# A change to a kernel

A Trainium2 kernel in raw Bass for eight cores. Each change is traced through the code before it is run; then its result is given, and at the end why.

## The inputs

From the reference program:

~~~python
D_MODEL = 1024
BATCH = 16
SEQ = 4096
DEPTH = 1
GRID_W = 64
CTX_LEN = 256
POOL_WIDTH = 512
POOL_WINDOWS = (2, 4, 8, 16)
POOL_GROUPS = len(POOL_WINDOWS)
POOL_GC = POOL_WIDTH // POOL_GROUPS
N_HEADS = 16
N_KV_HEADS = 4
GROUP = N_HEADS // N_KV_HEADS
HEAD_DIM = 64
ATTN_WIDTH = N_HEADS * HEAD_DIM
KV_WIDTH = N_KV_HEADS * HEAD_DIM
WINDOW = 128
Q_BLOCK = 128
ROPE_BASE = 10000.0
ROPE_AXIS_DIM = HEAD_DIM // 2
EPS = 1e-6
NEG_INF = -1e30
SPLITS = (POOL_WIDTH, POOL_WIDTH, ATTN_WIDTH, KV_WIDTH, KV_WIDTH, ATTN_WIDTH, 2 * D_MODEL)
IN_WIDTH = POOL_WIDTH * 2 + ATTN_WIDTH * 2 + KV_WIDTH * 2 + 2 * D_MODEL
K_OFF = 2 * POOL_WIDTH + ATTN_WIDTH
V_OFF = K_OFF + KV_WIDTH
kernel_name = "hybrid_pool_window_gqa_dit_block"
def setup_inputs(seed: int = 0) -> dict:
    key = jax.random.key(seed)
    ks = jax.random.split(key, 16)
    f32 = jnp.float32
    nrm = lambda k, shp, s: jax.random.normal(k, shp, f32) * s
    return {
        "x": nrm(ks[0], (BATCH, SEQ, D_MODEL), 1.0),
        "c": nrm(ks[1], (BATCH, D_MODEL), 1.0),
        "ctx": nrm(ks[2], (BATCH, CTX_LEN, D_MODEL), 1.0),
        "c_ctx": nrm(ks[3], (D_MODEL,), 1.0),
        "w_mod": nrm(ks[4], (DEPTH, D_MODEL, 3 * D_MODEL), 0.5 * D_MODEL ** -0.5),
        "b_mod": nrm(ks[5], (DEPTH, 3 * D_MODEL), 0.02),
        "norm_pre_g": 1.0 + nrm(ks[6], (DEPTH, D_MODEL), 0.05),
        "norm_post_g": 1.0 + nrm(ks[7], (DEPTH, D_MODEL), 0.05),
        "w_in": nrm(ks[8], (DEPTH, D_MODEL, IN_WIDTH), D_MODEL ** -0.5),
        "pool_w": nrm(ks[9], (DEPTH, POOL_GROUPS, POOL_GC, POOL_GC), POOL_GC ** -0.5),
        "pool_scale": 0.5 + nrm(ks[10], (DEPTH, POOL_WIDTH), 0.1),
        "sink": nrm(ks[11], (DEPTH, N_HEADS), 0.5),
        "w_branch_a": nrm(ks[12], (DEPTH, POOL_WIDTH, D_MODEL), POOL_WIDTH ** -0.5),
        "w_branch_b": nrm(ks[13], (DEPTH, ATTN_WIDTH, D_MODEL), ATTN_WIDTH ** -0.5),
        "w_out": nrm(ks[14], (DEPTH, D_MODEL, D_MODEL), D_MODEL ** -0.5),
    }
~~~

## The kernel

This version passes the check below. Parts that the changes do not touch are left out, as marked.

~~~python
import numpy as np
from contextlib import ExitStack
import concourse.bass as bass
import concourse.mybir as mybir
from concourse.ap import AP
from concourse.bass_utils import run_bass_kernel_spmd
F32 = mybir.dt.float32
BF16 = mybir.dt.bfloat16
AF = mybir.ActivationFunctionType
ALU = mybir.AluOpType
D = 1024
NCORES = 8
BPC = 2
# ... lines 14 to 26 left out
class Tracker:
# ... lines 28 to 33 left out
    def _need(self, eng, ev, waits):
# ... lines 35 to 44 left out
    def _apply_waits(self, eng, waits):
# ... lines 46 to 54 left out
    def emit(self, eng, fn, reads=(), writes=(), inc=True, dma_sem=None):
# ... lines 56 to 61 left out
        for b in reads:
            self._need(eng, b.last_w, waits)
            if b.excl:
                for r in b.readers:
                    if r[0] != eng:
                        self._need(eng, r, waits)
        for b in writes:
            self._need(eng, b.last_w, waits)
            for r in b.readers:
                self._need(eng, r, waits)
        self._apply_waits(eng, waits)
        if dma_sem is not None:
# ... lines 74 to 89 left out
        self.ops[eng].append((sorted(waits.items()), fn, incspec))
        return ev
    def barrier(self):
        allv = dict(self.count)
        for eng in ENGINES:
            waits = {}
            for key, val in allv.items():
                if val > 0 and self.known[eng].get(key, 0) < val:
                    if eng == "pe" and key == "pe":
                        continue
                    waits[key] = val
            self._apply_waits(eng, waits)
            if waits:
                self.ops[eng].append((sorted(waits.items()), None, None))
    def final_wait(self, eng, keys):
        waits = {k: self.count[k] for k in keys if self.count.get(k, 0) > 0}
        self._apply_waits(eng, waits)
        self.ops[eng].append((sorted(waits.items()), None, None))
    def replay_engine(self, eng, eobj, sems):
        for waits, fn, incspec in self.ops[eng]:
# ... lines 110 to 145 left out
    return np.concatenate([mid.reshape(128, 512), edge.reshape(128, 128)], axis=1).astype(np.float32)
def build_program(L, STOP=0):
    NT = L // 128
    nc = bass.Bass("TRN2", target_bir_lowering=False)
    def din(name, shape):
        return nc.dram_tensor(name, list(shape), F32, kind="ExternalInput").ap()
# ... lines 152 to 168 stand in the diff
    band_d = din("band", [128, 640])
    y_d = nc.dram_tensor("y", [BPC, L, D], F32, kind="ExternalOutput").ap()
    ggs_d = nc.dram_tensor("gg_scr", [BPC, D], F32, kind="ExternalOutput").ap()
    tr = Tracker()
    E = tr.emit
    es = ExitStack()
    semkeys = list(ENGINES)
    def pstep(t):
        return t[:].ap[0][0]
    def view(t, off, dims):
        a = t[:]
        return AP(a.tensor, a.offset + off, [[a.ap[0][0], 128]] + [list(d) for d in dims])
    def pview(t, p0, pn, off, dims):
        a = t[p0:p0 + pn]
        return AP(a.tensor, a.offset + off, [[a.ap[0][0], pn]] + [list(d) for d in dims])
# ... lines 184 to 195 stand in the diff
        sh = sb("sh", [128, 32], F32)
        gg = sb("gg", [128, D], F32)
        esink = sb("esink", [128, 16], F32)
# ... lines 199 to 201 left out
        pball = es.enter_context(nc.psum_tensor("pball", [128, NPB * 512], F32))
# ... lines 203 to 208 left out
        def next_bank():
            j = min((q for q in range(NPB) if q not in busy), key=lambda q: pbuf[q].touch)
            claim([j])
            return pball[:, j * 512:(j + 1) * 512], pbuf[j]
# ... lines 213 to 216 left out
        def hold_pair():
            j, bufs = next_pair()
# ... lines 219 to 222 left out
        def pbv(j, off, dims):
            return view(pball, j * 512 + off, dims)
        B = {}
        def bf(name):
            if name not in B:
                B[name] = Buf(name)
            return B[name]
        dma_sems = []
        def dsem(name):
            if name not in dma_sems:
                dma_sems.append(name)
            return name
        E("pool", lambda e: e.memset(mh[:], -0.5), writes=[bf("mh")])
# ... lines 236 to 361 stand in the diff
        yb = sb("yb", [128, D], BF16)
        krot = sb("krot", [128, 256], BF16)
        rt1 = sb("rt1", [128, 512], F32)
        rt2 = sb("rt2", [128, 512], F32)
        qT = sb("qT", [128, 8, 128], BF16)
# ... lines 367 to 384 stand in the diff
        c_eps1 = float(D * EPS)
        c_eps2 = float(D * 16.0 * EPS)
        work = []
        for b in range(BPC):
            for t in range(2):
                work.append(("ctx", b, t))
# ... lines 391 to 407 stand in the diff
            xt = xs_[k % NX]
            xb = bf(f"xt{k % NX}")
            E("act", lambda e: e.activation(out=xsb[:], in_=xt[:], func=AF.Square, accum_out=small[:, 0:1]),
              reads=[xb], writes=[bf("xsb"), bf("ss")])
            E("dve", lambda e: e.tensor_scalar_add(out=small[:, 1:2], in0=small[:, 0:1], scalar1=c_eps1), reads=[bf("ss")], writes=[bf("ssb")])
            E("pool", lambda e: e.tensor_tensor(out=small[:, 2:3], in0=small[:, 1:2], in1=mh[:], op=ALU.pow),
              reads=[bf("ssb"), bf("mh")], writes=[bf("rstd")])
        def norm_scale(k):
            if k >= NW:
                return
            xt = xs_[k % NX]
            E("act", lambda e: e.activation(out=xsb[:], in_=xt[:], func=AF.Copy, scale=small[:, 2:3]),
              reads=[bf(f"xt{k % NX}"), bf("rstd")], writes=[bf("xsb")])
        def turn(name, out, src, reads, writes):
            E("sp", lambda e: e.dma_start_transpose(out=out, in_=src), reads=reads, writes=writes, dma_sem=dsem("t_" + name))
        def norm_T(k):
            if k >= NW:
                return
            h3 = k % 3
            turn(f"x{h3}", hT[h3][:], xsb[:], [bf("xsb")], [bf(f"hT{h3}_{c}") for c in range(8)])
        def modulate(k):
            if k >= NW:
                return
            h3 = k % 3
            j = 2 if work[k][0] == "ctx" else work[k][1]
            for c in range(8):
# ... lines 434 to 459 stand in the diff
        def v_copy(pb, pbb, dst, dbuf):
            E("act", lambda e: e.activation(out=dst, in_=AP(pb.tensor, pb.offset + 256, [pb.ap[0], [64, 4], [1, 64]]), func=AF.Copy),
# ... lines 462 to 469 stand in the diff
            turn(f"k{ring}", kT[ring][:], krot[:], [bf("krot")], [bf(f"kT{ring}")])
        def do_xa(k):
            ring = k % NR
# ... lines 473 to 485 stand in the diff
        pt_next = [0]
        late_out = []
        def attend(k):
            _, b, i = work[k]
            ring, rprev, rnext = k % NR, (k - 1) % NR, (k + 1) % NR
            slot = k % NX
            h3 = k % 3
# ... lines 493 to 501 left out
            def qk(*which):
                todo = [(p, name) for p, name in which if name in blocks]
                got = []
                for p, name in todo:
                    kt, kb, koff, kpitch, _, _, _, _ = blocks[name]
# ... lines 507 to 525 left out
            def pv(p):
                j, bufs = hold_pair()
                names = list(held[p])
                for par in range(2):
                    for r in range(4):
                        for ti, name in enumerate(names):
                            _, _, _, _, vt, vb, voff, _ = blocks[name]
# ... lines 533 to 544 left out
                E("pool", lambda e: e.tensor_tensor(out=view(Gbr, 0, [[256, 2], [64, 4], [1, 64]]), in0=view(Gb, p * 512, [[64, 2], [128, 4], [1, 64]]),
                                                    in1=view(small, d0 + 8, [[4, 2], [1, 4], [0, 64]]), op=ALU.mult),
                  reads=[bf(f"Gb{p}"), bf(f"rec{p}")], writes=[bf("Gbr")])
                def fin():
                    release(j)
                    E("dve", lambda e: e.tensor_tensor(out=view(yb, p * 512, [[64, 2], [128, 4], [1, 64]]), in0=pbv(j, 0, [[512, 2], [128, 4], [1, 64]]),
# ... lines 551 to 579 stand in the diff
                for g in range(4):
                    def mm(rs, c0, c1, boff, start, stop, g=g):
                        E("pe", lambda e: e.matmul(out=pb[:, g * 128 + c0:g * 128 + c1], lhsT=xa[rs][:, g * 128:(g + 1) * 128],
                                                   rhs=band[:, boff:boff + c1 - c0], start=start, stop=stop),
# ... lines 584 to 592 left out
                        mm(ring, 0, 128, mid, True, False)
                    if i > 0:
# ... lines 595 to 607 stand in the diff
                pa, pab = next_bank()
                for c4 in range(4):
                    cd = rd * 4 + c4
                    for c in range(4):
# ... lines 612 to 631 stand in the diff
                j, bufs = hold_pair()
# ... lines 633 to 641 stand in the diff
                E("pool", lambda e: e.tensor_tensor(out=small[:, 6:7], in0=small[:, 5:6], in1=mh[:], op=ALU.pow),
                  reads=[bf("ss2s"), bf("mh")], writes=[bf("r2")])
                def fin():
                    release(j)
                    for nb in range(2):
# ... lines 647 to 650 left out
                        E("pool", lambda e, nb=nb, sc_=sc_: e.tensor_tensor(out=xs_[slot][:, nb * 512:(nb + 1) * 512], in0=xs_[slot][:, nb * 512:(nb + 1) * 512],
                                                                           in1=sc_[:], op=ALU.add),
                          reads=[scb, bf(f"xt{slot}")], writes=[bf(f"xt{slot}")])
                    E("sp", lambda e: e.dma_start(out=y_d[b, i * 128:(i + 1) * 128, :], in_=xs_[slot][:]), reads=[bf(f"xt{slot}")],
                      writes=[bf(f"xt{slot}")], dma_sem=dsem(f"d_y{slot}"))
# ... lines 656 to 740 stand in the diff
            attend(k)
        tr.final_wait("sp", [k for k in dma_sems if k.startswith("d_y")])
        print("sbuf remaining", nc.sbuf_bytes_remaining, {e: len(tr.ops[e]) for e in ENGINES})
        sems = {}
        for k in list(ENGINES) + dma_sems:
            sems[k] = es.enter_context(nc.semaphore(k))
        with nc.Block() as block:
            @block.sync
            def _(e):
                tr.replay_engine("sp", e, sems)
            @block.scalar
            def _(e):
                tr.replay_engine("act", e, sems)
            @block.vector
            def _(e):
                tr.replay_engine("dve", e, sems)
            @block.gpsimd
            def _(e):
                tr.replay_engine("pool", e, sems)
            @block.tensor
            def _(e):
                tr.replay_engine("pe", e, sems)
    return nc
def _prep_shared(w_mod, b_mod, norm_pre_g, norm_post_g, w_in, pool_w, pool_scale, sink, w_branch_a, w_branch_b, w_out, L):
# ... lines 765 to 767 left out
    colperm = (hp[:, None] * 64 + np.arange(64)[None, :]).reshape(-1)
    xa_c = w_in[:, 0:512]
    ga_c = w_in[:, 512:1024]
    q_c = w_in[:, 1024:2048][:, colperm]
    k_c = w_in[:, 2048:2304]
# ... lines 773 to 793 stand in the diff
        "band": band_tables(),
    }
    return shared
_PROGRAMS = {}
def kernel_impl(x, c, ctx, c_ctx, w_mod, b_mod, norm_pre_g, norm_post_g, w_in, pool_w, pool_scale,
# ... lines 799 to 803 left out
    Bn, L, _ = x.shape
# ... lines 805 to 808 left out
    for core in range(NCORES):
# ... lines 810 to 813 left out
        cT = np.ascontiguousarray(c3.reshape(4, 8, 128).transpose(2, 1, 0).reshape(128, 32))
# ... lines 815 to 827 left out
~~~

## The check

Each version is built for the chip and then run in the instruction-level simulator with its race detector on. The run must end, and the outputs must be finite and agree with the reference within bounds. A version can fail by a data race, a semaphore race, a deadlock, NaN or inf, wrong values, a read of memory that it has not written, or a refusal by the build. The simulator fills memory that was never written with NaN and refuses most reads of bytes that still belong to an earlier tile. The race detector takes semaphore waits and drains, with what follows from them, as order. Queue order serves between TensorE's matmuls and transposes, except in the row-tile case below; on another engine it does not order a compute instruction's write after an earlier compute instruction's read, whatever the distance. It also counts as data races, when nothing orders them, two engines on one PSUM bank and 32-partition quadrant, reads included; two matmuls from different row tiles of one tiling mode into one bank and quadrant; and two Pool instructions in which different Q7 cores both read or both write the same 16 partitions, the cores being counted from each operand's start partition. A wait on an engine's compute instruction covers its earlier compute instructions. Most reads of SBUF or PSUM bytes last written under another tensor's name are refused, padding included.

## Change 1, to the kernel above

~~~diff
--- before.py
+++ after.py
@@ -152,17 +152,10 @@
     x_d = din("x", [BPC, L, D])
     ctx_d = din("ctx", [BPC, CTX, D])
     cT_d = din("cT", [128, 32])
-    wtok_d = din("w_tok", [D, 3072])
-    wfeat_d = din("w_feat", [D, 2560])
-    wa_d = din("w_a", [512, D])
-    wb_d = din("w_b", [D, D])
-    wout_d = din("w_o", [D, D])
+    wall_d = din("w_all", [16, 128, 4096])
     poolw_d = din("pool_w", [128, 512])
-    wmod_d = din("w_mod", [D, 3072])
-    bmodT_d = din("b_modT", [128, 16])
-    bgate_d = din("b_gate", [1, D])
-    gpreT_d = din("g_preT", [128, 8])
-    gpost_d = din("g_post", [1, D])
+    wmod_d = din("w_mod", [6, 128, 4096])
+    cst_d = din("cst", [128, 44])
     pscale_d = din("pool_scale", [1, 512])
     sink_d = din("sink", [1, 16])
     rope_d = din("rope", [NT, 128, 128])
@@ -184,12 +177,10 @@
     with es:
         def sb(name, shape, dt, stack=es):
             return stack.enter_context(nc.sbuf_tensor("s_" + name, list(shape), dt))
-        Wtok = sb("Wtok", [128, 8, 3072], BF16)
-        Wfeat = sb("Wfeat", [128, 8, 2560], BF16)
+        W = sb("W", [128, 11, 8, 512], BF16)
         Wa = sb("Wa", [128, 4, D], BF16)
-        Wb = sb("Wb", [128, 8, D], BF16)
-        Wo = sb("Wo", [128, 8, D], BF16)
-        Wp = sb("Wp", [128, 4, 128], BF16)
+        Wb = sb("Wb", [128, 2, 8, 512], BF16)
+        Wo = sb("Wo", [128, 2, 8, 512], BF16)
         band = sb("band", [128, 640], BF16)
         mh = sb("mh", [128, 1], F32)
         gs = sb("gs", [128, 32], F32)
@@ -236,126 +227,11 @@
         def ld(dst_ap, src_ap, bname):
             s_ = dsem("d_" + bname)
             E("sp", lambda e: e.dma_start(out=dst_ap, in_=src_ap), writes=[bf(bname)], dma_sem=s_)
-        with ExitStack() as ps_:
-            NS = 5
-            stg = [sb(f"stg{i}", [128, 1536], F32, ps_) for i in range(NS)]
-            pscl = sb("pscl", [128, 512], F32, ps_)
-            sinkb = sb("sinkb", [128, 16], F32, ps_)
-            ld(pscl[:], pscale_d.partition_broadcast(128), "pscl")
-            ld(sinkb[:], sink_d.partition_broadcast(128), "sinkb")
-            cast_rr = {"i": 0, "s": 0}
-            def load_cast(dst_ap, src_ap, n, dst_buf, mul_ap=None):
-                si = cast_rr["s"] % NS
-                cast_rr["s"] += 1
-                sbuf_ = bf(f"stg{si}")
-                s_ = dsem(f"d_stg{si}")
-                E("sp", lambda e: e.dma_start(out=stg[si][:, 0:n], in_=src_ap), writes=[sbuf_], dma_sem=s_)
-                if mul_ap is not None:
-                    E("dve", lambda e: e.tensor_tensor(out=dst_ap, in0=stg[si][:, 0:n], in1=mul_ap, op=ALU.mult),
-                      reads=[sbuf_, bf("pscl")], writes=[dst_buf])
-                    return
-                ci = cast_rr["i"] % 2
-                cast_rr["i"] += 1
-                if ci == 0:
-                    E("dve", lambda e: e.tensor_copy(out=dst_ap, in_=stg[si][:, 0:n]), reads=[sbuf_], writes=[dst_buf])
-                else:
-                    E("act", lambda e: e.activation(out=dst_ap, in_=stg[si][:, 0:n], func=AF.Copy), reads=[sbuf_], writes=[dst_buf])
-            for k in range(8):
-                for h in range(2):
-                    load_cast(Wtok[:, k, h * 1536:(h + 1) * 1536], wtok_d[k * 128:(k + 1) * 128, h * 1536:(h + 1) * 1536], 1536, bf("Wtok"))
-            for k in range(8):
-                for h in range(2):
-                    load_cast(Wfeat[:, k, h * 1280:(h + 1) * 1280], wfeat_d[k * 128:(k + 1) * 128, h * 1280:(h + 1) * 1280], 1280, bf("Wfeat"))
-            for k in range(4):
-                load_cast(Wa[:, k, :], wa_d[k * 128:(k + 1) * 128, :], 1024, bf("Wa"))
-            for k in range(8):
-                load_cast(Wb[:, k, :], wb_d[k * 128:(k + 1) * 128, :], 1024, bf("Wb"))
-            for k in range(8):
-                load_cast(Wo[:, k, :], wout_d[k * 128:(k + 1) * 128, :], 1024, bf("Wo"))
-            load_cast(view(Wp, 0, [[1, 512]]), poolw_d, 512, bf("Wp"), mul_ap=pscl[:])
-            load_cast(band[:], band_d, 640, bf("band"))
-            E("act", lambda e: e.activation(out=esink[:], in_=sinkb[:], func=AF.Exp), reads=[bf("sinkb")], writes=[bf("esink")])
-            tr.barrier()
-        with ExitStack() as ps_:
-            wst = [sb(f"wst{i}", [128, 8, 512], F32, ps_) for i in range(2)]
-            cT = sb("cT", [128, 32], F32, ps_)
-            th = sb("th", [128, 32], F32, ps_)
-            sc = sb("sc", [128, 32], F32, ps_)
-            screp = [sb(f"screp{j}", [128, 8, 128], F32, ps_) for j in range(BPC)]
-            mT = sb("mT", [128, 64], F32, ps_)
-            bmodT = sb("bmodT", [128, 16], F32, ps_)
-            gpreT = sb("gpreT", [128, 8], F32, ps_)
-            bgate = sb("bgate", [128, D], F32, ps_)
-            gpost = sb("gpost", [128, D], F32, ps_)
-            gtmp = sb("gtmp", [128, 512], F32, ps_)
-            ggt1 = sb("ggt", [128, D], F32, ps_)
-            ggt = [ggt1, ggt1]
-            ld(cT[:], cT_d, "cT")
-            def load_wmod(blk):
-                wi = blk % 2
-                E("sp", lambda e: e.dma_start(
-                    out=wst[wi][:], in_=wmod_d[:, blk * 512:(blk + 1) * 512].rearrange("(k p) n -> p k n", p=128)),
-                  writes=[bf(f"wst{wi}")], dma_sem=dsem(f"d_wst{wi}"))
-            load_wmod(0)
-            load_wmod(1)
-            ld(bmodT[:], bmodT_d, "bmodT")
-            ld(gpreT[:], gpreT_d, "gpreT")
-            ld(bgate[:], bgate_d.partition_broadcast(128), "bgate")
-            ld(gpost[:], gpost_d.partition_broadcast(128), "gpost")
-            E("act", lambda e: e.activation(out=th[:], in_=cT[:], func=AF.Tanh, scale=0.5), reads=[bf("cT")], writes=[bf("th")])
-            E("dve", lambda e: e.scalar_tensor_tensor(out=sc[:], in0=th[:], scalar=1.0, in1=cT[:], op0=ALU.add, op1=ALU.mult),
-              reads=[bf("th"), bf("cT")], writes=[bf("sc")])
-            E("dve", lambda e: e.tensor_scalar_mul(out=sc[:], in0=sc[:], scalar1=0.5), reads=[bf("sc")], writes=[bf("sc")])
-            for j in range(BPC):
-                E("dve", lambda e, j=j: e.tensor_copy(out=screp[j][:], in_=view(sc, j, [[4, 8], [0, 128]])),
-                  reads=[bf("sc")], writes=[bf(f"screp{j}")])
-            psA, psAb = next_bank()
-            psG = [[next_bank() for nb in range(2)] for j in range(BPC)]
-            for blk in range(6):
-                wi = blk % 2
-                if blk < 4:
-                    for cc in range(4):
-                        ch = blk * 4 + cc
-                        for k in range(8):
-                            E("pe", lambda e, wi=wi, cc=cc, ch=ch, k=k: e.matmul(
-                                out=psA[:, ch * 4:(ch + 1) * 4], lhsT=wst[wi][:, k, cc * 128:(cc + 1) * 128],
-                                rhs=sc[:, k * 4:(k + 1) * 4], start=(k == 0), stop=(k == 7)),
-                              reads=[bf(f"wst{wi}"), bf("sc")], writes=[psAb], inc=(k == 7))
-                else:
-                    nb = blk - 4
-                    for j in range(BPC):
-                        pg, pgb = psG[j][nb]
-                        for k in range(8):
-                            E("pe", lambda e, wi=wi, j=j, k=k, pg=pg: e.matmul(
-                                out=pg[:, :], lhsT=screp[j][:, k, :], rhs=wst[wi][:, k, :], start=(k == 0), stop=(k == 7)),
-                              reads=[bf(f"wst{wi}"), bf(f"screp{j}")], writes=[pgb], inc=(k == 7))
-                if blk + 2 < 6:
-                    load_wmod(blk + 2)
-            E("dve", lambda e: e.tensor_tensor(out=view(mT, 0, [[4, 16], [1, 4]]), in0=view(psA, 0, [[4, 16], [1, 4]]),
-                                               in1=view(bmodT, 0, [[1, 16], [0, 4]]), op=ALU.add),
-              reads=[psAb, bf("bmodT")], writes=[bf("mT")])
-            E("dve", lambda e: e.tensor_copy(out=sh[:], in_=mT[:, 0:32]), reads=[bf("mT")], writes=[bf("sh")])
-            E("dve", lambda e: e.scalar_tensor_tensor(out=view(gs, 0, [[4, 8], [1, 4]]), in0=view(mT, 32, [[4, 8], [1, 4]]), scalar=1.0,
-                                                      in1=view(gpreT, 0, [[1, 8], [0, 4]]), op0=ALU.add, op1=ALU.mult),
-              reads=[bf("mT"), bf("gpreT")], writes=[bf("gs")])
-            E("dve", lambda e: e.tensor_scalar_mul(out=gs[:], in0=gs[:], scalar1=32.0), reads=[bf("gs")], writes=[bf("gs")])
-            E("dve", lambda e: e.tensor_scalar_mul(out=gpost[:], in0=gpost[:], scalar1=32.0), reads=[bf("gpost")], writes=[bf("gpost")])
-            for j in range(BPC):
-                for nb in range(2):
-                    pg, pgb = psG[j][nb]
-                    E("dve", lambda e, pg=pg, nb=nb: e.tensor_tensor(out=gtmp[:], in0=pg[:, :], in1=bgate[:, nb * 512:(nb + 1) * 512], op=ALU.add),
-                      reads=[pgb, bf("bgate")], writes=[bf("gtmp")])
-                    E("pool", lambda e, j=j, nb=nb: e.tensor_tensor(out=ggt[j][:, nb * 512:(nb + 1) * 512], in0=gtmp[:],
-                                                                 in1=gpost[:, nb * 512:(nb + 1) * 512], op=ALU.mult),
-                      reads=[bf("gtmp"), bf("gpost")], writes=[bf("ggt")])
-                E("sp", lambda e, j=j: e.dma_start(out=ggs_d[j:j + 1, :], in_=ggt[j][0:1, :]), reads=[bf("ggt")], writes=[bf("ggs")],
-                  dma_sem=dsem(f"d_ggs{j}"))
-            tr.barrier()
-        NX = 3
+        NX = 4
         NR = 3
         NPT = 6
         xs_ = [sb(f"xt{i}", [128, D], F32) for i in range(NX)]
-        ropet = [sb(f"ropet{i}", [128, 128], F32) for i in range(NX)]
+        ropet = [sb(f"ropet{i}", [128, 128], F32) for i in range(2)]
         xsb = sb("xsb", [128, D], BF16)
         hT = [sb(f"hT{i}", [128, 8, 128], BF16) for i in range(3)]
         qrot = sb("qrot", [128, D], BF16)
@@ -367,18 +243,89 @@
         kT = [sb(f"kT{i}", [128, 2, 128], BF16) for i in range(NR)]
         Vr = [sb(f"Vr{i}", [128, 4, 66], BF16) for i in range(NR)]
         xa = [sb(f"xa{i}", [128, 512], BF16) for i in range(NR)]
-        ttmp = sb("ttmp", [128, 512], BF16)
         Gb = sb("Gb", [128, D], BF16)
         Gbr = sb("Gbr", [128, 512], F32)
         Ga = sb("Ga", [128, 512], BF16)
-        Tm = sb("Tm", [128, 3, 512], BF16)
+        Tm = sb("Tm", [128, 4, 512], BF16)
         PT = [sb(f"PT{i}", [128, 2, 512], BF16) for i in range(NPT)]
         pooled = sb("pooled", [128, 512], BF16)
         ybT = sb("ybT", [128, 8, 128], BF16)
         mgT = sb("mgT", [128, 8, 128], BF16)
-        mu = [sb(f"mu{i}", [128, 512], F32) for i in range(2)]
+        mu = sb("mu", [128, 512], F32)
         mv = sb("mv", [128, 512], F32)
         small = sb("small", [128, 64], F32)
+        def as32(t, off, dims):
+            a = t[:].bitcast(F32)
+            return AP(a.tensor, a.offset + off, [[a.ap[0][0], 128]] + [list(d) for d in dims])
+        PRE = [bf("mu")]
+        cT, th, sc, mT, cst, ggT, sinkb = (view(mu, o, [[1, n]]) for o, n in ((0, 32), (32, 32), (64, 32), (96, 32), (128, 44), (192, 32), (224, 16)))
+        bmodT, gpreT, gpostT, sel = (lambda d, o=o, st=st: view(mu, 128 + o, d) for o, st in ((0, 0), (24, 0), (32, 0), (40, 0)))
+        mgb = [bf("mgT0"), bf("mgT1")]
+        def pre(eng, fn, reads=(), writes=(), **kw):
+            return E(eng, fn, reads=list(reads) + PRE, writes=writes, **kw)
+        pre("sp", lambda e: e.dma_start(out=cst, in_=cst_d), writes=[bf("cst")], dma_sem=dsem("d_cst"))
+        pre("sp", lambda e: e.dma_start(out=cT, in_=cT_d), writes=[bf("cT")], dma_sem=dsem("d_cT"))
+        E("pool", lambda e: e.memset(as32(mgT, 0, [[1, 512]]), 0.0), writes=mgb)
+        wst = [(Wb, [bf("Wb0"), bf("Wb1")]), (Wo, [bf("Wo0"), bf("Wo1")])]
+        def load_wmod(blk):
+            t, bufs = wst[blk % 2]
+            E("sp", lambda e: e.dma_start(out=as32(t, 0, [[1, 4096]]), in_=wmod_d[blk]), writes=bufs, dma_sem=dsem(f"d_wst{blk % 2}"))
+        def wload(idx, dst, names, after=()):
+            E("pool", lambda e: e.dma_start(out=dst, in_=wall_d[idx]), reads=[bf(n) for n in after], writes=[bf(n) for n in names],
+              dma_sem=dsem(f"w{idx}"))
+        def wmod_block(blk):
+            t, bufs = wst[blk % 2]
+            pb, pbb = next_bank()
+            for k in range(8):
+                p0 = 64 * (k % 2)
+                E("pe", lambda e, k=k, p0=p0: e.matmul(out=pb[p0:p0 + 64, :], lhsT=as32(mgT, k * 64, [[1, 64]]), rhs=as32(t, k * 512, [[1, 512]]),
+                                                       start=(k < 2), stop=(k >= 6)),
+                  reads=bufs + mgb, writes=[pbb], inc=(k == 7))
+            mt, mtb = (mv, bf("mv")) if blk % 2 or blk > 3 else (Gbr, bf("Gbr"))
+            E("dve", lambda e: e.tensor_copy(out=mt[:], in_=pb), reads=[pbb], writes=[mtb])
+            ps, psb = next_bank()
+            for cc in range(4):
+                pre("pe", lambda e, cc=cc: e.matmul(out=ps[:, cc * 4:cc * 4 + 4], lhsT=mt[:, cc * 128:(cc + 1) * 128], rhs=sel([[1, 4]]), start=True, stop=True),
+                    reads=[mtb, bf("cst")], writes=[psb], inc=(cc == 3))
+            pv3 = AP(ps.tensor, ps.offset, [ps.ap[0], [4, 4], [1, 4]])
+            bm = AP(mu[:].tensor, mu[:].offset + 128 + blk * 4, [[mu[:].ap[0][0], 128], [1, 4], [0, 4]])
+            half = blk % 2
+            if blk < 2:
+                pre("dve", lambda e: e.tensor_tensor(out=view(sh, half * 16, [[4, 4], [1, 4]]), in0=pv3, in1=bm, op=ALU.add),
+                    reads=[psb, bf("cst")], writes=[bf(f"sh{half}")])
+                return
+            pre("dve", lambda e: e.tensor_tensor(out=view(mu, 96 + half * 16, [[4, 4], [1, 4]]), in0=pv3, in1=bm, op=ALU.add),
+                reads=[psb, bf("cst")], writes=[bf(f"mT{half}")])
+            if blk < 4:
+                g_ = view(gs, half * 16, [[4, 4], [1, 4]])
+                pre("dve", lambda e: e.scalar_tensor_tensor(out=g_, in0=view(mu, 96 + half * 16, [[4, 4], [1, 4]]), scalar=1.0,
+                                                            in1=view(mu, 128 + 24 + half * 4, [[1, 4], [0, 4]]), op0=ALU.add, op1=ALU.mult),
+                    reads=[bf(f"mT{half}"), bf("cst")], writes=[bf(f"gs{half}")])
+                pre("dve", lambda e: e.tensor_scalar_mul(out=g_, in0=g_, scalar1=32.0), reads=[bf(f"gs{half}")], writes=[bf(f"gs{half}")])
+                return
+            pre("dve", lambda e: e.scalar_tensor_tensor(out=view(mu, 192 + half * 16, [[4, 4], [1, 4]]), in0=view(mu, 96 + half * 16, [[4, 4], [1, 4]]), scalar=32.0,
+                                                        in1=view(mu, 128 + 32 + half * 4, [[1, 4], [0, 4]]), op0=ALU.mult, op1=ALU.mult),
+                reads=[bf(f"mT{half}"), bf("cst")], writes=[bf(f"ggT{half}")])
+        def store_gate():
+            for j in range(BPC):
+                pre("sp", lambda e, j=j: e.dma_start(out=ggs_d[j].rearrange("(c p) -> p c", p=128), in_=view(mu, 192 + j, [[4, 8]]), allow_slow_non_contiguous=True),
+                    reads=[bf("ggT0"), bf("ggT1")], writes=[bf(f"ggs{j}")], dma_sem=dsem(f"d_ggs{j}"))
+        def load_gate(b):
+            E("sp", lambda e: e.dma_start(out=gg[:], in_=ggs_d[b:b + 1, :].partition_broadcast(128)),
+              reads=[bf(f"ggs{b}")], writes=[bf("gg")], dma_sem=dsem("d_gg"))
+        def fold():
+            E("dve", lambda e: e.tensor_tensor(out=pooled[:], in0=as32(yb, 0, [[1, 512]]), in1=as32(ybT, 0, [[1, 512]]), op=ALU.mult),
+              reads=[bf("yb0"), bf("yb1"), bf("ybT0"), bf("ybT1")], writes=[bf("pooled")])
+            for k in range(8):
+                pb, pbb = next_bank()
+                for g in range(4):
+                    E("pe", lambda e, k=k, g=g, pb=pb: e.matmul(out=pb[:, g * 128:(g + 1) * 128], lhsT=view(Wo, g * 1024 + k * 128, [[1, 128]]),
+                                                         rhs=pooled[:, g * 128:(g + 1) * 128], start=True, stop=True),
+                      reads=[bf("Wo0"), bf("pooled")], writes=[pbb], inc=(g == 3))
+                if k % 2:
+                    E("dve", lambda e, k=k, pb=pb: e.tensor_copy(out=W[:, 3, k, :], in_=pb), reads=[pbb], writes=[bf("W3")])
+                else:
+                    E("act", lambda e, k=k, pb=pb: e.activation(out=W[:, 3, k, :], in_=pb, func=AF.Copy), reads=[pbb], writes=[bf("W3")])
         for i in range(NR):
             E("pool", lambda e, i=i: e.memset(Vr[i][:, :, 64:66], 1.0), writes=[bf(f"Vr{i}")])
         E("pool", lambda e: e.memset(vc[:, :, :, 64:66], 1.0), writes=[bf("vc")])
@@ -391,17 +338,19 @@
             for i in range(NT):
                 work.append(("lat", b, i))
         NW = len(work)
+        loaded = set()
         def issue_load(k):
-            if k >= NW:
+            if k >= NW or k in loaded:
                 return
+            loaded.add(k)
             kind, b, i = work[k]
             slot = k % NX
             src = ctx_d if kind == "ctx" else x_d
             E("sp", lambda e: e.dma_start(out=xs_[slot][:], in_=src[b, i * 128:(i + 1) * 128, :]),
               writes=[bf(f"xt{slot}")], dma_sem=dsem(f"d_x{slot}"))
             if kind == "lat":
-                E("sp", lambda e: e.dma_start(out=ropet[slot][:], in_=rope_d[i]), writes=[bf(f"ropet{slot}")],
-                  dma_sem=dsem(f"d_rope{slot}"))
+                E("sp", lambda e: e.dma_start(out=ropet[k % 2][:], in_=rope_d[i]), writes=[bf(f"ropet{k % 2}")],
+                  dma_sem=dsem(f"d_rope{k % 2}"))
         def norm_stat(k):
             if k >= NW:
                 return
@@ -434,26 +383,26 @@
                 E("dve", lambda e, c=c: e.tensor_scalar(out=hT[h3][:, c, :], in0=hT[h3][:, c, :],
                                                         scalar1=gs[:, c * 4 + j:c * 4 + j + 1], scalar2=sh[:, c * 4 + j:c * 4 + j + 1],
                                                         op0=ALU.mult, op1=ALU.add),
-                  reads=[bf(f"hT{h3}_{c}"), bf("gs"), bf("sh")], writes=[bf(f"hT{h3}_{c}")])
+                  reads=[bf(f"hT{h3}_{c}"), bf(f"gs{c // 4}"), bf(f"sh{c // 4}")], writes=[bf(f"hT{h3}_{c}")])
         def proj_tok(k, nb):
             pb, pbb = next_bank()
             h3 = k % 3
             for c in range(8):
-                E("pe", lambda e, c=c: e.matmul(out=pb, lhsT=hT[h3][:, c, :], rhs=Wtok[:, c, nb * 512:(nb + 1) * 512],
+                E("pe", lambda e, c=c: e.matmul(out=pb, lhsT=hT[h3][:, c, :], rhs=W[:, nb, c, :],
                                                 start=(c == 0), stop=(c == 7)),
-                  reads=[bf(f"hT{h3}_{c}"), bf("Wtok")], writes=[pbb], inc=(c == 7))
+                  reads=[bf(f"hT{h3}_{c}"), bf(f"W{nb}")], writes=[pbb], inc=(c == 7))
             return pb, pbb
         def rope(pb, pbb, nheads, rslot, out_t, out_off, out_buf):
             n = nheads * 64
-            rb = bf(f"ropet{rslot}")
-            cc = view(ropet[rslot], 0, [[0, nheads], [1, 64]])
+            rb = bf(f"ropet{rslot % 2}")
+            cc = view(ropet[rslot % 2], 0, [[0, nheads], [1, 64]])
             po = pb.offset
             E("dve", lambda e: e.tensor_tensor(out=view(rt1, 0, [[64, nheads], [1, 64]]), in0=AP(pb.tensor, po, [pb.ap[0], [64, nheads], [1, 64]]), in1=cc, op=ALU.mult),
               reads=[pbb, rb], writes=[bf("rt1")])
             for a in range(2):
                 E("dve", lambda e, a=a: e.tensor_tensor(out=view(rt2, 32 * a, [[64, nheads], [16, 2], [1, 16]]),
                                                         in0=AP(pb.tensor, po + 32 * a + 16, [pb.ap[0], [64, nheads], [-16, 2], [1, 16]]),
-                                                        in1=view(ropet[rslot], 64 + 32 * a, [[0, nheads], [16, 2], [1, 16]]), op=ALU.mult),
+                                                        in1=view(ropet[rslot % 2], 64 + 32 * a, [[0, nheads], [16, 2], [1, 16]]), op=ALU.mult),
                   reads=[pbb, rb], writes=[bf(f"rt2_{a}")])
             E("pool", lambda e: e.tensor_tensor(out=out_t[:, out_off:out_off + n], in0=rt1[:, 0:n], in1=rt2[:, 0:n], op=ALU.add),
               reads=[bf("rt1"), bf("rt2_0"), bf("rt2_1")], writes=[out_buf])
@@ -462,8 +411,8 @@
               reads=[pbb], writes=[dbuf])
         def do_kv(k):
             ring = k % NR
-            pb, pbb = proj_tok(k, 2)
-            rope(pb, pbb, 4, k % NX, krot, 0, bf("krot"))
+            pb, pbb = proj_tok(k, 0)
+            rope(pb, pbb, 4, k, krot, 0, bf("krot"))
             v_copy(pb, pbb, Vr[ring][:, :, 0:64], bf(f"Vr{ring}"))
         def do_kT(k):
             ring = k % NR
@@ -473,13 +422,13 @@
             pb, pbb = proj_tok(k, 3)
             E("act", lambda e: e.activation(out=xa[ring][:], in_=pb, func=AF.Copy), reads=[pbb], writes=[bf(f"xa{ring}")])
         def do_q(k, nb):
-            pb, pbb = proj_tok(k, nb)
-            rope(pb, pbb, 8, k % NX, qrot, nb * 512, bf(f"qrot{nb}"))
+            pb, pbb = proj_tok(k, 1 + nb)
+            rope(pb, pbb, 8, k, qrot, nb * 512, bf(f"qrot{nb}"))
         def do_qT(k, nb):
             turn(f"q{nb}", qT[:, nb * 4:nb * 4 + 4, :], qrot[:, nb * 512:(nb + 1) * 512], [bf(f"qrot{nb}")], [bf(f"qT{nb}")])
         def stage_ctx(k):
             t = work[k][2]
-            pb, pbb = proj_tok(k, 2)
+            pb, pbb = proj_tok(k, 0)
             E("act", lambda e: e.activation(out=krot[:], in_=AP(pb.tensor, pb.offset, [pb.ap[0], [1, 256]]), func=AF.Copy), reads=[pbb], writes=[bf("krot")])
             v_copy(pb, pbb, vc[:, t, :, 0:64], bf("vc"))
             turn("kc", kTc[:, :, t * 128:(t + 1) * 128], krot[:], [bf("krot")], [bf("kTc")])
@@ -551,29 +500,28 @@
                                                        in1=view(Gbr, 0, [[256, 2], [64, 4], [1, 64]]), op=ALU.mult),
                       reads=bufs + [bf("Gbr")], writes=[bf(f"yb{p}")])
                 return fin
-            def feat_group(ch0):
+            def feat_group(blk):
                 pb, pbb = next_bank()
                 for c4 in range(4):
-                    ch = ch0 + c4
                     for c in range(8):
-                        E("pe", lambda e, c4=c4, ch=ch, c=c: e.matmul(
-                            out=pb[:, c4 * 128:(c4 + 1) * 128], lhsT=Wfeat[:, c, ch * 128:(ch + 1) * 128], rhs=hT[h3][:, c, :],
+                        E("pe", lambda e, c4=c4, c=c: e.matmul(
+                            out=pb[:, c4 * 128:(c4 + 1) * 128], lhsT=W[:, blk, c, c4 * 128:(c4 + 1) * 128], rhs=hT[h3][:, c, :],
                             start=(c == 0), stop=(c == 7)),
-                          reads=[bf(f"hT{h3}_{c}"), bf("Wfeat")], writes=[pbb], inc=(c == 7 and c4 == 3))
+                          reads=[bf(f"hT{h3}_{c}"), bf(f"W{blk}")], writes=[pbb], inc=(c == 7 and c4 == 3))
                 return pb, pbb
             def silu_gate(pb, pbb, dst, dbuf):
-                E("act", lambda e: e.activation(out=ttmp[:], in_=pb, func=AF.Tanh, scale=0.5), reads=[pbb], writes=[bf("ttmp")])
-                E("dve", lambda e: e.scalar_tensor_tensor(out=dst, in0=ttmp[:], scalar=1.0, in1=pb, op0=ALU.add, op1=ALU.mult),
-                  reads=[bf("ttmp"), pbb], writes=[dbuf])
+                E("act", lambda e: e.activation(out=dst, in_=pb, func=AF.Tanh, scale=0.5), reads=[pbb], writes=[dbuf])
+                E("dve", lambda e: e.scalar_tensor_tensor(out=dst, in0=dst, scalar=1.0, in1=pb, op0=ALU.add, op1=ALU.mult),
+                  reads=[dbuf, pbb], writes=[dbuf])
             def do_gb(nb):
                 pb, pbb = proj_tok(k, 4 + nb)
                 silu_gate(pb, pbb, Gb[:, nb * 512:(nb + 1) * 512], bf(f"Gb{nb}"))
             def do_ga():
-                pb, pbb = feat_group(0)
+                pb, pbb = feat_group(6)
                 silu_gate(pb, pbb, Ga[:], bf("Ga"))
             def do_gm(half, rd):
-                pb, pbb = feat_group(4 + half * 8 + rd * 4)
-                t = half * (1 + rd)
+                pb, pbb = feat_group(7 + half + 2 * rd)
+                t = half * 2 + rd
                 E("act", lambda e: e.activation(out=Tm[:, t, :], in_=pb, func=AF.Tanh, scale=0.5), reads=[pbb], writes=[bf(f"Tm{t}")])
             def do_pool1():
                 pb, pbb = next_bank()
@@ -595,13 +543,6 @@
                         mm(rprev, 0, 8, edge + 16, False, i == NT - 1)
                     if i < NT - 1:
                         mm(rnext, 120, 128, edge + 24, False, True)
-                E("dve", lambda e: e.tensor_copy(out=pooled[:], in_=pb), reads=[pbb], writes=[bf("pooled")])
-            def do_pool2():
-                pb, pbb = next_bank()
-                for g in range(4):
-                    E("pe", lambda e, g=g: e.matmul(out=pb[:, g * 128:(g + 1) * 128], lhsT=Wp[:, g, :], rhs=pooled[:, g * 128:(g + 1) * 128],
-                                                    start=True, stop=True),
-                      reads=[bf("pooled"), bf("Wp")], writes=[pbb], inc=(g == 3))
                 E("dve", lambda e: e.tensor_tensor(out=pooled[:], in0=pb, in1=Ga[:], op=ALU.mult),
                   reads=[pbb, bf("Ga")], writes=[bf("pooled")])
             def do_A(rd):
@@ -612,20 +553,21 @@
                         E("pe", lambda e, c4=c4, cd=cd, c=c: e.matmul(out=pa[:, c4 * 128:(c4 + 1) * 128], lhsT=Wa[:, c, cd * 128:(cd + 1) * 128],
                                                                      rhs=pooled[:, c * 128:(c + 1) * 128], start=(c == 0), stop=(c == 3)),
                           reads=[bf("pooled"), bf("Wa")], writes=[pab], inc=(c == 3 and c4 == 3))
-                E("dve", lambda e: e.scalar_tensor_tensor(out=mu[rd][:], in0=Tm[:, 0, :], scalar=1.0, in1=pa, op0=ALU.add, op1=ALU.mult),
-                  reads=[bf("Tm0"), pab], writes=[bf(f"mu{rd}")])
+                first = [bf(n) for n in ("cst", "ggT0", "ggT1", "mT0", "mT1")] if b == 0 and i == 0 else []
+                E("dve", lambda e: e.scalar_tensor_tensor(out=mu[:], in0=Tm[:, rd, :], scalar=1.0, in1=pa, op0=ALU.add, op1=ALU.mult),
+                  reads=[bf(f"Tm{rd}"), pab], writes=[bf("mu")] + first)
             def do_B(rd):
                 pbk, pbkb = next_bank()
                 for c4 in range(4):
                     cd = rd * 4 + c4
                     for c in range(8):
-                        E("pe", lambda e, c4=c4, cd=cd, c=c: e.matmul(out=pbk[:, c4 * 128:(c4 + 1) * 128], lhsT=Wb[:, c, cd * 128:(cd + 1) * 128],
+                        E("pe", lambda e, c4=c4, cd=cd, c=c: e.matmul(out=pbk[:, c4 * 128:(c4 + 1) * 128], lhsT=Wb[:, rd, c, c4 * 128:(c4 + 1) * 128],
                                                                      rhs=ybT[:, c, :], start=(c == 0), stop=(c == 7)),
-                          reads=[bf(f"ybT{c // 4}"), bf("Wb")], writes=[pbkb], inc=(c == 7 and c4 == 3))
-                E("dve", lambda e: e.scalar_tensor_tensor(out=mv[:], in0=Tm[:, 1 + rd, :], scalar=1.0, in1=pbk, op0=ALU.add, op1=ALU.mult),
-                  reads=[bf(f"Tm{1 + rd}"), pbkb], writes=[bf("mv")])
-                E("pool", lambda e: e.tensor_tensor(out=view(mgT, rd * 512, [[1, 512]]), in0=mu[rd][:], in1=mv[:], op=ALU.add),
-                  reads=[bf(f"mu{rd}"), bf("mv")], writes=[bf(f"mgT{rd}")])
+                          reads=[bf(f"ybT{c // 4}"), bf(f"Wb{rd}")], writes=[pbkb], inc=(c == 7 and c4 == 3))
+                E("dve", lambda e: e.scalar_tensor_tensor(out=mv[:], in0=Tm[:, 2 + rd, :], scalar=1.0, in1=pbk, op0=ALU.add, op1=ALU.mult),
+                  reads=[bf(f"Tm{2 + rd}"), pbkb], writes=[bf("mv")])
+                E("pool", lambda e: e.tensor_tensor(out=view(mgT, rd * 512, [[1, 512]]), in0=mu[:], in1=mv[:], op=ALU.add),
+                  reads=[bf("mu"), bf("mv")], writes=[bf(f"mgT{rd}")])
             def do_ybT(p):
                 turn(f"y{p}", ybT[:, p * 4:p * 4 + 4, :], yb[:, p * 512:(p + 1) * 512], [bf(f"yb{p}")], [bf(f"ybT{p}")])
             def do_out():
@@ -633,9 +575,9 @@
                 for kh in range(2):
                     for nb in range(2):
                         for c in range(4 * kh, 4 * kh + 4):
-                            E("pe", lambda e, nb=nb, c=c: e.matmul(out=pbv(j, nb * 512, [[1, 512]]), lhsT=mgT[:, c, :], rhs=Wo[:, c, nb * 512:(nb + 1) * 512],
+                            E("pe", lambda e, nb=nb, c=c: e.matmul(out=pbv(j, nb * 512, [[1, 512]]), lhsT=mgT[:, c, :], rhs=Wo[:, nb, c, :],
                                                                    start=(c == 0), stop=(c == 7)),
-                              reads=[bf(f"mgT{c // 4}"), bf("Wo")], writes=[bufs[nb]], inc=(c == 7))
+                              reads=[bf(f"mgT{c // 4}"), bf(f"Wo{nb}")], writes=[bufs[nb]], inc=(c == 7))
                 E("act", lambda e: e.activation(out=xsb[:], in_=pbv(j, 0, [[1, 1024]]), func=AF.Square, accum_out=small[:, 3:4]),
                   reads=bufs, writes=[bf("xsb"), bf("ss2")])
                 E("dve", lambda e: e.tensor_scalar_add(out=small[:, 5:6], in0=small[:, 3:4], scalar1=c_eps2), reads=[bf("ss2")], writes=[bf("ss2s")])
@@ -656,85 +598,154 @@
                 return fin
             prior = late_out.pop() if late_out else None
             fin = None
-            qk((0, "self"), (0, "prev"))
+            early = b == 0 and i < 2
+            def AB(rd):
+                if prior:
+                    prior[0](rd)
+                    prior[1](rd)
+            issue_load(k + 2)
+            qk((0, "self"), (0, "c0"))
+            if not early:
+                AB(0)
             if nk is not None:
                 do_kv(nk)
                 do_kT(nk)
-            if prior:
-                prior[0](0)
-            qk((0, "c0"), (0, "c1"))
-            if prior:
-                prior[0](1)
+            qk((0, "c1"), (0, "prev"))
+            if not early:
+                AB(1)
             if nk is not None:
                 do_q(nk, 0)
+            if prior and not early:
+                fin = prior[2]()
             qk((0, "next"), (1, "self"))
-            if prior:
-                fin = prior[1]()
             if nk is not None:
                 do_q(nk, 1)
             do_gb(0)
+            if early and i == 0:
+                wload(9, W[:, 9], ["W9"])
+                wload(10, W[:, 10], ["W10"])
+                load_wmod(4)
+                load_wmod(5)
             if fin is not None:
                 fin()
-            issue_load(k + 2)
-            fin0 = pv(0)
             if nk is not None:
                 do_qT(nk, 0)
                 do_xa(nk)
+            fin0 = pv(0)
             qk((1, "prev"), (1, "c0"))
+            do_gb(1)
             fin0()
-            do_ybT(0)
-            do_gb(1)
+            if not early or i == 0:
+                do_ybT(0)
             qk((1, "c1"), (1, "next"))
             if nk is not None:
                 do_qT(nk, 1)
             do_ga()
-            do_pool1()
-            do_gm(0, 0)
-            fin1 = pv(1)
-            do_pool2()
-            norm_stat(k + 2)
-            do_gm(1, 0)
-            fin1()
-            do_ybT(1)
-            do_A(0)
-            norm_scale(k + 2)
-            norm_T(k + 2)
-            do_gm(0, 1)
-            do_A(1)
-            do_gm(1, 1)
-            modulate(k + 2)
-            late_out.append((do_B, do_out))
+            if early and i == 0:
+                wload(11, Wa[:], ["Wa"])
+            if early and i == 1:
+                wmod_block(4)
+                wload(12, Wb[:, 0], ["Wb0"])
+                wload(13, Wb[:, 1], ["Wb1"])
+                wmod_block(5)
+                wload(14, Wo[:, 0], ["Wo0"])
+                wload(15, Wo[:, 1], ["Wo1"])
+                store_gate()
+                load_gate(0)
+                norm_stat(k + 2)
+                norm_scale(k + 2)
+                norm_T(k + 2)
+                modulate(k + 2)
+                fin1 = pv(1)
+                fin1()
+                AB(0)
+                AB(1)
+                do_ybT(0)
+                do_ybT(1)
+                do_pool1()
+                prior[2]()()
+                do_gm(0, 0)
+                do_gm(1, 0)
+                do_gm(0, 1)
+                do_gm(1, 1)
+            else:
+                do_pool1()
+                do_gm(0, 0)
+                norm_stat(k + 2)
+                fin1 = pv(1)
+                do_gm(1, 0)
+                fin1()
+                do_ybT(1)
+                norm_scale(k + 2)
+                norm_T(k + 2)
+                do_gm(0, 1)
+                do_gm(1, 1)
+                modulate(k + 2)
+            late_out.append((do_A, do_B, do_out))
             if nk is None:
-                late_out.pop()
-                do_B(0)
-                do_B(1)
-                do_out()()
-        def fetch(k):
-            issue_load(k)
+                prior = late_out.pop()
+                AB(0)
+                AB(1)
+                prior[2]()()
+        def norm(k):
             norm_stat(k)
             norm_scale(k)
             norm_T(k)
-            modulate(k)
+        issue_load(0)
+        load_wmod(0)
         issue_load(1)
-        fetch(0)
-        norm_stat(1)
-        norm_scale(1)
-        norm_T(1)
-        modulate(1)
+        load_wmod(1)
+        issue_load(2)
+        pre("sp", lambda e: e.dma_start(out=sinkb, in_=sink_d.partition_broadcast(128)), writes=[bf("sinkb")], dma_sem=dsem("d_sink"))
+        E("sp", lambda e: e.dma_start(out=as32(yb, 0, [[1, 512]]), in_=poolw_d), writes=[bf("yb0"), bf("yb1")], dma_sem=dsem("d_poolw"))
+        E("sp", lambda e: e.dma_start(out=as32(ybT, 0, [[1, 512]]), in_=pscale_d.partition_broadcast(128)), writes=[bf("ybT0"), bf("ybT1")], dma_sem=dsem("d_pscl"))
+        pre("act", lambda e: e.activation(out=th, in_=cT, func=AF.Tanh, scale=0.5), reads=[bf("cT")], writes=[bf("th")])
+        pre("dve", lambda e: e.scalar_tensor_tensor(out=sc, in0=th, scalar=1.0, in1=cT, op0=ALU.add, op1=ALU.mult),
+            reads=[bf("th"), bf("cT")], writes=[bf("sc")])
+        pre("dve", lambda e: e.tensor_scalar_mul(out=as32(mgT, 0, [[64, 8], [1, 4]]), in0=view(mu, 64, [[4, 8], [1, 4]]), scalar1=0.5),
+            reads=[bf("sc")], writes=mgb)
+        pre("act", lambda e: e.activation(out=esink[:], in_=sinkb, func=AF.Exp), reads=[bf("sinkb")], writes=[bf("esink")])
+        for kk in range(3):
+            norm(kk)
+        wmod_block(0)
+        load_wmod(2)
+        wmod_block(1)
+        load_wmod(3)
+        issue_load(3)
+        wload(0, W[:, 0], ["W0"], after=["Wb0"])
+        wload(1, W[:, 1], ["W1"])
+        wload(2, W[:, 2], ["W2"])
+        wmod_block(2)
+        wmod_block(3)
+        wload(3, Wo[:, 0], ["Wo0"])
+        E("pool", lambda e: e.dma_start(out=band[:], in_=band_d), writes=[bf("band")], dma_sem=dsem("d_band"))
+        for kk in range(3):
+            modulate(kk)
         for k in range(NW):
             kind, b, i = work[k]
             if kind == "ctx":
-                if i == 0:
-                    E("sp", lambda e, b=b: e.dma_start(out=gg[:], in_=ggs_d[b:b + 1, :].partition_broadcast(128)),
-                      reads=[bf("ggs")], writes=[bf("gg")], dma_sem=dsem("d_gg"))
+                issue_load(k + 2)
+                if i == 0 and b > 0:
+                    load_gate(b)
                 stage_ctx(k)
-                fetch(k + 2)
+                if k:
+                    norm(k + 2)
+                    modulate(k + 2)
                 continue
             if i == 0:
                 do_kv(k)
+                do_kT(k)
+                if k == 2:
+                    wload(4, W[:, 4], ["W4"])
                 do_q(k, 0)
+                if k == 2:
+                    wload(5, W[:, 5], ["W5"])
                 do_q(k, 1)
-                do_kT(k)
+                if k == 2:
+                    wload(6, W[:, 6], ["W6"])
+                    fold()
+                    wload(7, W[:, 7], ["W7"])
+                    wload(8, W[:, 8], ["W8"])
                 do_xa(k)
                 do_qT(k, 0)
                 do_qT(k, 1)
@@ -773,21 +784,21 @@
     v_c = w_in[:, 2304:2560]
     gb_c = w_in[:, 2560:3584][:, colperm]
     gm_c = w_in[:, 3584:5632]
-    w_tok = f(np.concatenate([q_c, k_c, v_c, xa_c, gb_c], axis=1))
-    w_feat = f(np.concatenate([ga_c, gm_c], axis=1))
+    blk = lambda m: np.ascontiguousarray(m.reshape(-1, 128, m.shape[1]).transpose(1, 0, 2).reshape(128, 4096))
+    half = lambda m, n: blk(m[:, n * 512:(n + 1) * 512])
     b_mod = f(b_mod)[0]
+    wb = f(w_branch_b)[0][colperm, :]
+    wo = f(w_out)[0]
+    wm = f(w_mod)[0]
+    w_all = [blk(np.concatenate([k_c, v_c], axis=1)), half(q_c, 0), half(q_c, 1), blk(np.ascontiguousarray(xa_c.T)),
+             half(gb_c, 0), half(gb_c, 1), blk(ga_c), half(gm_c, 0), half(gm_c, 2), half(gm_c, 1), half(gm_c, 3),
+             blk(f(w_branch_a)[0]), half(wb, 0), half(wb, 1), half(wo, 0), half(wo, 1)]
+    sel = (np.arange(128)[:, None] % 64 == np.arange(4)[None, :]).astype(np.float32)
     shared = {
-        "w_tok": w_tok,
-        "w_feat": w_feat,
-        "w_a": f(w_branch_a)[0],
-        "w_b": f(f(w_branch_b)[0][colperm, :]),
-        "w_o": f(w_out)[0],
+        "w_all": np.stack(w_all),
         "pool_w": f(f(pool_w)[0].transpose(1, 0, 2).reshape(128, 512)),
-        "w_mod": f(w_mod)[0],
-        "b_modT": f(b_mod[0:2048].reshape(16, 128).T),
-        "b_gate": f(b_mod[2048:3072].reshape(1, D)),
-        "g_preT": f(f(norm_pre_g)[0].reshape(8, 128).T),
-        "g_post": f(f(norm_post_g)[0].reshape(1, D)),
+        "w_mod": np.stack([half(wm, n) for n in range(6)]),
+        "cst": f(np.concatenate([b_mod.reshape(24, 128).T, f(norm_pre_g)[0].reshape(8, 128).T, f(norm_post_g)[0].reshape(8, 128).T, sel], axis=1)),
         "pool_scale": f(f(pool_scale)[0].reshape(1, 512)),
         "sink": f(f(sink)[0][hp].reshape(1, 16)),
         "rope": rope_tables(L),
~~~

### Trace

1. Hunks in order.
- DRAM inputs: `w_all` [16,128,4096], `w_mod` [6,128,4096] and `cst` [128,44] replace nine tensors.
- SBUF weights: `W` [128,11,8,512], `Wb` and `Wo` as [128,2,8,512]; `Wp` goes.
- Both prologue scopes and both barriers go. `NX` is 4, and there are two `ropet`.
- `ttmp` goes, `Tm` has four parts, `mu` is single. New: `as32`, `pre`, `wmod_block`, `fold`, gate store and load.
- `issue_load` gains `loaded`; `gs`/`sh` bufs split in halves; projections take new block numbers.
- `silu_gate` works in place; `do_pool2` goes; `do_A` moves into the next attend.
- Schedule, prelude, main loop and host packing are rewritten.

2. Space, in bytes. Weights 90112+8192+16384+16384 = 131072; band 1280, mh 4, gs and sh 256, gg 4096, esink 64. `kTc` and `vc` are declared in left-out lines; from their indexing they take 1024 and 1056. That is 138852. Working tiles: xt 16384, ropet 1024, xsb 2048, hT 6144, qrot 2048, yb 2048, krot 512, rt1/rt2 4096, qT 2048, kT 1536, Vr 1584, xa 3072, Gb 2048, Gbr 2048, Ga 1024, Tm 4096, PT 12288, pooled 1024, ybT and mgT 4096, mu and mv 4096, small 256 = 73520. The total is 212372 against about 208 KiB (the Trainium skill's SBUF page: 224 KiB less 16 KiB). It fits by about 400 bytes, 512 above the old steady state.

3. `wmod_block` matmuls: `out=pb[p0:p0 + 64, :]`, `p0 = 64 * (k % 2)`, `start=(k < 2)`. Does the start of k=1 clear the partial of k=0? k=0 writes quadrants 0-1, k=1 quadrants 2-3. The PSUM page of the Trainium skill clears only the quadrants written, so k=0 survives. K is 128 for both, so these are column tiles of one row tile, not the forbidden pair. All 128 rows are written before `tensor_copy` reads `pb`.

4. Values there. `mgT` is 512 fp32 words; the memset zeroes them, then `[[64, 8], [1, 4]]` places four columns in each group of 64. Rows 0-3 hold even k, rows 64-67 odd k. `sel` is `p % 64 == j`, so the second matmul adds both and turns the row into [128,4] chunks. Bias offset `128 + blk * 4` stays in 128..151, gpre is at 152..159, gpost at 160..167, sel at 168..171. The gate is 32·(gate+bias)·gpost at 192 + 4c + j, and `view(mu, 192 + j, [[4, 8]])` reads exactly that.

5. Do the small tables under `mu` get overwritten early? Every `pre` registers as a reader of `mu`. The first writer is `do_A` of tile 0, called by `AB(0)` in attend of tile 1, after `store_gate()`. It writes `mu` and `first`, so it waits for the readers and the DMA that reads ggT. `sinkb`, `th` and `sc` are covered by the `mu` reader entries.

6. Weight staging in `Wb`/`Wo`. Blocks 0,2,4 use Wb; 1,3,5 use Wo. `wload(3, Wo[:, 0], ["Wo0"])` follows `wmod_block(3)`; `fold` reads it at k=2; `load_wmod(5)` writes Wo0/Wo1 in attend(2), after it, with its waits. In attend(3), block 4 is consumed, then loads 12 and 13 fill Wb; block 5, then 14 and 15 fill Wo. `mgT` keeps its conditioning until `do_B`, which follows. The copies of blocks 4 and 5 use `mv`, and `Gbr` of `pv(0)` was already read by `fin0()`. These are casting DMAs from Pool, the engine the Trainium skill's DMA page requires for a cast.

7. `fold`: host block 3 is `xa_c.T`, [p, g·1024+d]. `lhsT=view(Wo, g * 1024 + k * 128, ...)` times `pooled` gives W_xa·poolw·scale into `W[:, 3, k, :]`. The token band and the within-group channel mix commute, so removing `do_pool2` keeps the value. W3 is complete before `do_xa(2)`. yb and ybT, the fp32 staging, are first overwritten by attend(2), after the fold's recorded read.

8. Block numbers: `feat_group(7 + half + 2 * rd)` gives 7, 8, 9, 10; the host holds gm parts 0, 2, 1, 3. So half 0 takes parts 0,1 and half 1 takes 2,3. `Tm` index `half * 2 + rd` matches the reads at `rd` and `2 + rd`. Blocks 9 and 10 are loaded in attend(2) before `do_gm(0, 1)`.

9. Slots. `issue_load(k + 2)` at the top of attend(k) uses the xt slot of k−2, whose y store was emitted in attend(k−1). For k=2: slot 0, ctx tile 0, already normed. For k=3: slot 1. A middle k=10: slot 0, tile 8, stored in attend(9). `ropet[k % 2]` was last read for tile k in attend(k−1), or before attend when i is 0. At the batch change, with C the first ctx index, loads C+2 and C+3 take slots of C−2 and C−1, both finished because `nk is None` drains the last tile.

10. hT: the prelude norms 0, 1, 2; k=0 skips; k=1 norms 3 into hT0 after `stage_ctx(0)` read it. attend(3) norms 5 into hT2, while it uses hT0 and tile 4 uses hT1. For batch 1 the last two attends norm C and C+1. No tile is missed.

11. Late A and B. Are `pooled`, `ybT` and `Tm` of tile k kept until `AB` in attend(k+1)? Normally both AB calls precede `do_ybT(0)`, `do_pool1` and `do_gm`. In attend(3) AB comes late, but both ybT turns, `do_pool1` and all `do_gm` come after it. `prior` is reassigned for the last tile and the closure `AB` reads the new one.

12. Attention order. Five blocks of p=0 and one of p=1 precede `pv(0)`: six PT for `NPT = 6`, as before. `do_qT(nk, 0)` follows the last p=0 qk. `do_gb(1)` precedes `pv(1)`. Held banks: `fin` is released before `pv(0)` holds its pair, and `fin0()` before `pv(1)`; at most two of the banks are held.

13. Gate and semaphores: `load_gate(0)` reads `ggs0`, whose wait is the full `d_ggs0` count, and gg is ready before the first `prior[2]()()`. For batch 1 it follows the last reader of gg. Each `w{idx}` is used once; reused ones write the same buffer again, after the earlier wait. Waits always point to earlier emitted work, so removing the barriers adds no cycle.

14. Residue at the builder: a [128,8,512] destination with a [128,4096] source in `wload`, the keyword `allow_slow_non_contiguous`, and the fp32 bitcast inside `AP`. The element counts agree (4096 each). The left-out lines of `emit` for a Pool DMA and those defining `sc_` in `fin` cannot be read; the Trainium skill does not say more on the builder's shape test.

15. Weighing: no printed line gives a stale read or an unordered pair. The riskiest new access is the `mu` overlay, closed by `writes=[bf("mu")] + first`; next is the two-column-tile accumulation, closed by the quadrant rule. What remains is a builder refusal, possible but unsupported. The forecast is a pass.

Verdict before the run: it passes the check (chance of passing: 75 in 100).

### Result

The version passed the check.

## Why change 1 passed

A near version failed with a data race:

~~~text
PsumBankConflict: PSUM bank conflict (core 0): Activation READ(pball) and the earlier PE WRITE(pball) both use PSUM bank 4, partitions 0-31, and nothing orders them: the earlier instruction is PE instruction #113 and engine Activation is only synchronized with PE instructions through #92.
Prior Instruction I-10768 :  PE Matmult out=[dt.float32@pball_set+2048:[[4096, 128], [1, 128]]] in=[dt.bfloat16@s_pooled_set:[[512, 128], [1, 128]], dt.bfloat16@s_Wo_set+768:[[8192, 128], [1, 128]]] start_tensor_calc=True stop_tensor_calc=True tile_size=(128, 128) tile_position=(0, 0) 
[cut]
~~~

From that version to this one:

~~~diff
--- before.py
+++ after.py
@@ -320,11 +320,11 @@
                 pb, pbb = next_bank()
                 for g in range(4):
-                    E("pe", lambda e, k=k, g=g: e.matmul(out=pb[:, g * 128:(g + 1) * 128], lhsT=view(Wo, g * 1024 + k * 128, [[1, 128]]),
+                    E("pe", lambda e, k=k, g=g, pb=pb: e.matmul(out=pb[:, g * 128:(g + 1) * 128], lhsT=view(Wo, g * 1024 + k * 128, [[1, 128]]),
                                                          rhs=pooled[:, g * 128:(g + 1) * 128], start=True, stop=True),
                       reads=[bf("Wo0"), bf("pooled")], writes=[pbb], inc=(g == 3))
                 if k % 2:
-                    E("dve", lambda e, k=k: e.tensor_copy(out=W[:, 3, k, :], in_=pb), reads=[pbb], writes=[bf("W3")])
+                    E("dve", lambda e, k=k, pb=pb: e.tensor_copy(out=W[:, 3, k, :], in_=pb), reads=[pbb], writes=[bf("W3")])
                 else:
-                    E("act", lambda e, k=k: e.activation(out=W[:, 3, k, :], in_=pb, func=AF.Copy), reads=[pbb], writes=[bf("W3")])
+                    E("act", lambda e, k=k, pb=pb: e.activation(out=W[:, 3, k, :], in_=pb, func=AF.Copy), reads=[pbb], writes=[bf("W3")])
         for i in range(NR):
             E("pool", lambda e, i=i: e.memset(Vr[i][:, :, 64:66], 1.0), writes=[bf(f"Vr{i}")])
~~~

`E` only stores the lambda: `emit` appends `fn` to `self.ops[eng]`, and `replay_engine` runs it later. The dependency buffers are fixed at once. `fold` rebinds `pb` on each of eight trips, so its three lambdas need `pb=pb` to access the bank that `pbb` tracks. `k` and `g` are bound the same way.

The near version left `pb` free in those lambdas, so on replay all eight trips use the last trip's bank. The message fits. Output offset 2048 is 4·512, bank 4. `s_Wo_set+768` is `g * 1024 + k * 128` with g=0, k=6, and that matmul is PE instruction #113. Twenty-one matmuls earlier is #92, k=0, g=3, the one with `inc=(g == 3)`. The reader is therefore likely the Activation copy of k=0. It waited for its own trip, while its late-bound `pb` reads the bank into which k=6 also writes. The waits followed `pbb`, the accesses did not.

The deciding rule is Python closure binding plus deferred replay, from the code. That two engines may not share a bank and quadrant unordered is the PSUM skill page's rule and the message's. In `wmod_block`, `feat_group` and `do_A` the bank name is local to one call and bound once, so free use is sound there.

The trace in hindsight. The forecast was right, but its deciding ground, step 15's list of risky accesses, omits the one the near version broke. Step 7 checks the fold's values and order and never asks which `pb` the stored lambdas see.

Step 1 is false where it says that the three inputs "replace nine tensors". Ten old declarations go, five weights, the old `w_mod` and four small tables.

The totals of step 2 (212372 bytes, 512 more than before) recount correctly, though `kTc` and `vc` are inferred from left-out lines. Step 14 rested on left-out lines and builder behaviour; the pass settles its doubts about the casting load shapes, the keyword and the bitcast for build and simulator. A chip run of these is not run.

To carry over. Where a builder stores lambdas and replays them later, check in each new loop that every name rebound per trip, the PSUM bank as well as the index, is bound as a default, because the dependency tracker sees the bank of emit time.
